# A change to a kernel

A Trainium2 kernel in Tile. Each change is traced through the code before it is run; then its result is given, and at the end why.

## The inputs

From the reference program:

~~~python
D_MODEL = 1024
BATCH = 1
SEQ = 256
DEPTH = 2
A_HEADS = 4
A_DK = 64
A_DV = 64
B_HEADS = 8
B_GROUPS = 2
B_HPG = B_HEADS // B_GROUPS
B_DH = 64
C_HEADS = 4
C_DH = 64
MIX_WIDTH = A_HEADS * A_DV + B_HEADS * B_DH + C_HEADS * C_DH
D_FF = 4 * D_MODEL
ROPE_THETA = 500000.0
ROT_DIM = B_DH // 4
EPS = 1e-6
NEG_BIG = -1e30
POS_BIG = 1e30
TINY = 1e-30
HGRN_CHUNK = 64
CMP_BLOCK = 32
CMP_STRIDE = 16
CMP_HIDDEN = 128
SEL_BLOCK = 64
SEL_TOPK = 16
WINDOW = 512
NSA_QBLOCK = 64
FOX_QBLOCK = 128
IN_SPLIT = (
    A_HEADS * A_DK, A_HEADS * A_DK, A_HEADS * A_DV, A_HEADS * A_DV,
    B_HEADS * B_DH,
    B_GROUPS * B_DH, B_GROUPS * B_DH,
    B_GROUPS * B_DH, B_GROUPS * B_DH,
    B_GROUPS * B_DH, B_GROUPS * B_DH,
    3 * B_HEADS,
    C_HEADS * C_DH, C_HEADS * C_DH, C_HEADS * C_DH, C_HEADS,
)
IN_WIDTH = sum(IN_SPLIT)
kernel_name = "hybrid_hgrn2_nsa_fox_block"
_drawn_inputs = setup_inputs
def setup_inputs(seed: int = 0) -> dict:
    key = jax.random.key(seed)
    ks = jax.random.split(key, 17)
    def nrm(k, shape, scale):
        return jax.random.normal(k, shape, jnp.float32) * scale
    return {
        'x': nrm(ks[0], (BATCH, SEQ, D_MODEL), 1.0),
        'norm1_g': 1.0 + nrm(ks[1], (DEPTH, D_MODEL), 0.02),
        'w_in': nrm(ks[2], (DEPTH, D_MODEL, IN_WIDTH), D_MODEL ** -0.5),
        'hgrn_lb_logits': nrm(ks[3], (DEPTH, A_HEADS * A_DK), 0.1),
        'hgrn_onorm_g': 1.0 + nrm(ks[4], (DEPTH, A_DV), 0.02),
        'nsa_qn_g': 1.0 + nrm(ks[5], (DEPTH, B_DH), 0.02),
        'nsa_kn_g': 1.0 + nrm(ks[6], (DEPTH, B_DH), 0.02),
        'nsa_cmp_pos': nrm(ks[7], (DEPTH, 2, CMP_BLOCK, B_DH), 0.02),
        'nsa_cmp_w1': nrm(ks[8], (DEPTH, 2, CMP_BLOCK * B_DH, CMP_HIDDEN), (CMP_BLOCK * B_DH) ** -0.5),
        'nsa_cmp_w2': nrm(ks[9], (DEPTH, 2, CMP_HIDDEN, B_DH), CMP_HIDDEN ** -0.5),
        'fox_qn_g': 1.0 + nrm(ks[10], (DEPTH, C_DH), 0.02),
        'fox_kn_g': 1.0 + nrm(ks[11], (DEPTH, C_DH), 0.02),
        'fox_fb': 2.0 + nrm(ks[12], (DEPTH, C_HEADS), 0.1),
        'w_o': nrm(ks[13], (DEPTH, MIX_WIDTH, D_MODEL), MIX_WIDTH ** -0.5),
        'norm2_g': 1.0 + nrm(ks[14], (DEPTH, D_MODEL), 0.02),
        'w_up': nrm(ks[15], (DEPTH, D_MODEL, D_FF), D_MODEL ** -0.5),
        'w_down': nrm(ks[16], (DEPTH, D_FF, D_MODEL), D_FF ** -0.5),
    }
def setup_inputs(seed=0):
    import zlib
    import numpy as np
    out = dict(_drawn_inputs(seed))
    spreads = {}
    factors = {'norm1_g': 2.723,
     'hgrn_lb_logits': 4.158,
     'hgrn_onorm_g': 7.522,
     'nsa_qn_g': 8.0,
     'nsa_kn_g': 8.0,
     'nsa_cmp_pos': 8.0,
     'fox_qn_g': 8.0,
     'fox_kn_g': 8.0,
     'fox_fb': 54.576,
     'norm2_g': 5.049}
    for name, (base, spread) in spreads.items():
        noise = np.random.default_rng([zlib.crc32(name.encode()), seed]).standard_normal(out[name].shape)
        drawn = base * np.exp(spread * noise) if base else spread * noise
        out[name] = jnp.asarray(drawn.astype(out[name].dtype))
    for name, factor in factors.items():
        out[name] = (out[name] * factor).astype(out[name].dtype)
    return out
~~~

## The kernel

This version passes the check below. Parts that the changes do not touch are left out, as marked.

~~~python
import math
from contextlib import ExitStack
import numpy as np
import concourse.bass as bass
import concourse.tile as tile
from concourse import mybir
from concourse._compat import with_exitstack
F32 = mybir.dt.float32
F32R = mybir.dt.float32r
U8 = mybir.dt.uint8
AF = mybir.ActivationFunctionType
ALU = mybir.AluOpType
AX = mybir.AxisListType
PSUM = bass.MemoryType.PSUM
P = 128
S = 256
D = 1024
KT = D // P
FF = 4096
DEPTH = 2
DH = 64
EPS = 1e-6
TINY = 1e-30
NEG = -1e30
NCMP = 15
CLAMP = -80.0
THETA = 500000.0
COL = dict(aq=0, af=256, ai=512, ag=768, bq=1024, bkc=1536, bvc=1664, bks=1792, bvs=1920,
           bkw=2048, bvw=2176, bg=2304, cq=2328, ck=2584, cv=2840, cf=3096, end=3100)
CHUNKS = [
# ... lines 31 to 37 left out
    ("q1", [(1280, 1536)]),
    ("vg", [(1920, 2048), (2176, 2304), (2304, 2328), (3096, 3100)]),
    ("cq", [(2328, 2584)]),
    ("ck", [(2584, 2840)]),
    ("cv", [(2840, 3096)]),
]
FIRST = ("cv", "kk", "q0")
ORDER = ("+ag", "+af", "+cmp", "+aq", "kk", "af", "aq", "cmp", "t0", "+vg", "q0", "t1", "t2", "t3", "vg", "b2",
         "b1", "w0", "t4", "w1", "cv", "+ai", "w2", "w3", "ai", "t5", "kc", "b0", "+q1", "q1", "cb0", "t6", "b3",
         "cb1", "pb0", "forget", "a_out", "+ck", "+cq", "ck", "pb1", "cq", "b4", "b5", "b6", "c0", "pb2", "b7",
         "pb3", "c1", "wo0", "pc0", "wo1", "c3", "wo2", "c2", "pc1", "wo3")
WO_LAST = (0, 1, 2, 3)
WBUFS = (5, 6, 5)
SCALE_ACT = (1, 3, 4, 5)
CHUNK_N = {n: sum(b - a for a, b in c) for n, c in CHUNKS}
CHUNK_OFF = {}
_o = 0
for _n, _c in CHUNKS:
    CHUNK_OFF[_n] = _o
    _o += KT * CHUNK_N[_n]
WIN_COLS = _o
C_ID = 0
C_MASK = C_ID + P
C_KCM = C_MASK + 3 * P
C_ROPE = C_KCM + 32
C_ROPEC = C_ROPE + 64
C_BONE = C_ROPEC + 32
C_NEGU = C_BONE + 2
C_HM = C_NEGU + 2 * P
C_CCM = C_HM
C_ONE = C_CCM + 2
C_END = C_ONE + P
V_BQG = 0
V_BKG = 1
V_CQG = 2
V_CKG = 3
V_POS = 4
# ... lines 75 to 77 left out
V_ON = V_BK16 + 16
V_FB = V_ON + 1
V_LB = V_FB + 4
V_G2 = V_LB + 4
V_G1 = V_G2 + KT
V_END = V_G1 + KT
def const_table():
    c = np.zeros((P, C_END + 320), np.float32)
    r = np.arange(P)
    c[:, C_ID:C_ID + P] = np.eye(P)
    c[:, C_MASK + P:C_MASK + 2 * P] = np.where(r[None, :] <= r[:, None], 0.0, NEG)
    n = np.arange(16)
# ... lines 90 to 92 left out
    inv = np.power(np.float32(THETA), -np.arange(0, 16, 2, dtype=np.float32) / np.float32(16)).astype(np.float32)
    def cs(pos):
        a = pos.astype(np.float32)[:, None] * inv[None, :]
        co, si = np.cos(a).astype(np.float32), np.sin(a).astype(np.float32)
        return np.concatenate([co, co, si, si], axis=1)
    for t in range(2):
        c[:, C_ROPE + 32 * t:C_ROPE + 32 * t + 32] = cs(t * P + r)
    for g in range(2):
        c[32 * g:32 * g + NCMP, C_ROPEC:C_ROPEC + 32] = cs(np.arange(NCMP) * 16 + 31)
    c[:64, C_BONE] = 1.0
    c[64:, C_BONE + 1] = 1.0
# ... lines 104 to 110 left out
    c[:, C_CCM] = np.where(r % 32 == 1, -1.0, 0.0)
    c[:, C_ONE:C_ONE + P] = 1.0
    return c
@with_exitstack
def tile_block(ctx: ExitStack, tc: tile.TileContext, x_in, win, wo, wup, wdn, w1, vec, cst, out, dbg=None):
    nc = tc.nc
    V, A, G, PE = nc.vector, nc.scalar, nc.gpsimd, nc.tensor
    dbg = dbg or (lambda name, ap: None)
    A.add_instruction(mybir.InstLoadActFuncSet(
        name=nc.get_next_instruction_name(), act_func_set_id=6, ins=[], outs=[]))
    cpool = ctx.enter_context(tc.tile_pool(name="cpool", bufs=1))
    wpool = ctx.enter_context(tc.tile_pool(name="wpool", bufs=1))
    apool = ctx.enter_context(tc.tile_pool(name="apool", bufs=1))
    pp = ctx.enter_context(tc.tile_pool(name="psum", bufs=1, space=PSUM))
    cnt = [0]
    after = [None]
    last_exp = [None]
    def act_exp(*a, **k):
        if after[0] is None:
            r = A.activation(*a, **k)
        else:
            with tc.issue_after(after[0]):
                r = A.activation(*a, **k)
        last_exp[0] = r.ins
        return r
    def act_sigmoid(*a, **k):
        with tc.issue_after(last_exp[0]):
            return A.activation(*a, **k)
    def T(shape, dt=F32, tag=None, bufs=1, pool=None):
        cnt[0] += 1
        return (pool or apool).tile(shape, dt, name=f"{tag}_{cnt[0]}", tag=tag, bufs=bufs)
    BANKS = {"acc": 2, "pa": 1, "sc": 2, "tr": 2, "pv": 1}
    def bank(tag):
        return T([P, 512], F32, tag, BANKS[tag], pp)
    def s2():
        return T([P, 512], tag="s2", bufs=4)
    def sA():
        return T([P, 512], tag="sA", bufs=3)
    x = T([P, 2, D], tag="x", pool=cpool)
    nc.sync.dma_start(x[:, 0, 0:512], x_in[0:P, 0:512])
    cs = T([P, C_END], tag="cst", pool=cpool)
    nc.sync.dma_start(cs[:, C_ID:C_ID + P], cst[:, C_ID:C_ID + P])
    ident = cs[:, C_ID:C_ID + P]
    hm = T([P, 5, 64], U8, tag="hm", pool=cpool)
    ones_r = T([P, P], F32R, tag="ones_r", pool=cpool)
    Qbd = T([P, 2, 2, S], tag="Qbd", pool=cpool)
    AT = T([P, 8, P], tag="AT", pool=cpool)
    LF = T([P, 2, P], tag="LF", pool=cpool)
    KS = T([P, 2, 512], F32R, tag="KS", pool=cpool)
    KLO = T([P, 1024], F32R, tag="KLO", pool=cpool)
    KC = T([P, 2, 32], F32R, tag="KC", pool=cpool)
    VC = T([96, 2, 192], F32R, tag="VC", pool=cpool)
    PCS = T([P, 8, 96], F32R, tag="PCS", pool=cpool)
    hidT = T([P, 2, 2, 32], tag="hidT", pool=cpool)
    for z in (Qbd, AT, LF, hidT, KC.bitcast(F32), VC.bitcast(F32), PCS.bitcast(F32)):
        G.memset(z, 0.0)
    KLB = KLO[0:64, :].rearrange("p (g n) -> p g n", g=2)
    KLC = KLO[64:128, :].rearrange("p (h t) -> p h t", h=4)
    def load(src, n):
        raw = T([P, 1024], F32, "raw", WBUFS[0], wpool)
        nc.sync.dma_start(raw[:, :n], src)
        return raw
    def load_split(src, n, parts=1):
        raw = load(src, n)
        hi = T([P, 1024], F32R, "whi", WBUFS[1], wpool)
        lo = T([P, 1024], F32R, "wlo", WBUFS[2], wpool)
        for i in range(parts):
            c0 = slice(i * n // parts, (i + 1) * n // parts)
            A.activation(hi[:, c0], raw[:, c0], AF.Copy)
            V.tensor_sub(lo[:, c0], raw[:, c0], hi[:, c0].bitcast(F32))
        return hi, lo
    def mm3(ps, a, w, start, stop):
        (ah, al), (wh, wl) = a, w
        PE.matmul(ps, ah, wh, start=start, stop=False)
        PE.matmul(ps, ah, wl, start=False, stop=False)
        PE.matmul(ps, al, wh, start=False, stop=stop)
    def evac_split(dh, dl, ps):
        A.activation(dh, ps, AF.Copy)
        V.tensor_sub(dl, ps, dh.bitcast(F32))
    def gain_split(dh, dl, ps, gcol):
        A.activation(dh, ps, AF.Copy, scale=gcol)
        V.scalar_tensor_tensor(dl, ps, gcol, dh.bitcast(F32), ALU.mult, ALU.subtract)
    def rsqrt(ss, n, a, b, parts=P, st="n", out=None, rms=None):
        v = T([P, 8], tag=f"rs_v{st}", bufs=2)[:parts, :n]
# ... lines 195 to 197 left out
        if rms is not None:
            for t in range(2):
                V.tensor_scalar(v[:, 4 * t:4 * t + 4], ss[:, 4 * t:4 * t + 4], rms[:, t, a:a + 1], b, ALU.mult, ALU.add)
        elif a is None:
            v = ss
        else:
            V.tensor_scalar(v, ss, a, b, ALU.mult, ALU.add)
        act_exp(y, v, AF.Ln)
        act_exp(y, y, AF.Exp, scale=-0.5)
        V.scalar_tensor_tensor(q, y, -0.5, y, ALU.mult, ALU.mult)
        V.tensor_mul(q, q, v)
        if rms is not None:
            y4 = y.rearrange("p (t h) -> p t h", t=2)
            V.tensor_mul(y4, y4, rms[:, :, 0:1].to_broadcast([P, 2, 4]))
        V.scalar_tensor_tensor(r, q, 1.5, y, ALU.add, ALU.mult)
        return r
    def norm_stats(t):
        junk = T([P, 1024], tag="big0", bufs=4)
        ss = T([P, 4], tag="nss", bufs=4)
        for n in range(2):
            c0 = slice(n * 512, n * 512 + 512)
            A.activation(junk[:, c0], x[:, t, c0], AF.Square, accum_out=ss[:, n:n + 1])
        V.tensor_scalar(ss[:, 2:3], ss[:, 0:1], 1.0 / D, EPS, ALU.mult, ALU.add)
        V.scalar_tensor_tensor(ss[:, 3:4], ss[:, 1:2], 1.0 / D, ss[:, 2:3], ALU.mult, ALU.add)
        return ss[:, 3:4]
    def w_tiles(L, name):
        n = CHUNK_N[name]
        k0 = 0
        for ks in ((4, 4) if n <= 256 else (3, 3, 2)):
            o = CHUNK_OFF[name] + k0 * n
            first = L == 0 and name == FIRST[0] and k0 == 0
            hi, lo = load_split(win[L, :, o:o + ks * n], ks * n, ks if first else 1)
            yield k0, ks, n, hi, lo
            k0 += ks
    def kt_split():
        return [[T([P, 4, S], F32R, "kt4", 6) for _ in range(2)] for _ in range(2)]
    def kt_parts(a, k, sl):
        return a[k // 4][0][:, k % 4, sl], a[k // 4][1][:, k % 4, sl]
    ALL = slice(0, S)
    def gain_splits(a, ks, sl, ps, vt, v0):
        w = (sl.stop - sl.start)
        src = [ps[:, i * w:(i + 1) * w] for i in range(len(ks))]
        for k, p in zip(ks, src):
            A.activation(kt_parts(a, k, sl)[0], p, AF.Copy, scale=vt[:, v0 + k:v0 + k + 1])
        for k, p in zip(ks, src):
            hi, lo = kt_parts(a, k, sl)
            V.scalar_tensor_tensor(lo, p, vt[:, v0 + k:v0 + k + 1], hi.bitcast(F32), ALU.mult, ALU.subtract)
    def begin(L):
        vt = T([P, V_END], tag="vec", bufs=1, pool=cpool)
        if L:
            nc.sync.dma_start(vt, vec[L])
        else:
            nc.sync.dma_start(vt[:, V_G2:], vec[0, :, V_G2:])
        hT = kt_split()
        rms = T([P, 2, 4], tag="rms", bufs=1)
        wg = w_tiles(L, FIRST[0])
        return vt, rms, hT, wg, [next(wg)]
    def norm1(st, t):
        vt, rms, hT, _, _ = st
        for n in range(2):
            ps = bank("tr")
            for b in range(4):
                k = n * 4 + b
                PE.transpose(ps[:, b * P:(b + 1) * P], x[:, t, k * P:(k + 1) * P], ident)
            gain_splits(hT, range(n * 4, n * 4 + 4), slice(t * P, (t + 1) * P), ps, vt, V_G1)
    def norm1_scale(st, t):
        r = rsqrt(norm_stats(t), 1, None, None, out=st[1][:, t, 0:1])
        V.tensor_mul(st[1][:, t, 1:2], r, r)
        V.tensor_scalar(st[1][:, t, 2:3], st[1][:, t, 1:2], 1.0 / DH, None, ALU.mult)
        V.tensor_scalar(st[1][:, t, 3:4], r, -1.0, None, ALU.mult)
# ... lines 268 to 273 left out
    for L in range(DEPTH):
        vt, rms, hT, wg, tile0 = st
        def mm_tok(ps, t, tl, start, stop):
            k0, ks, n, hi, lo = tl
            sl = slice(t * P, (t + 1) * P)
            for k in range(ks):
                kk = k0 + k
                mm3(ps, kt_parts(hT, kk, sl), (hi[:, k * n:(k + 1) * n], lo[:, k * n:(k + 1) * n]),
                    start and kk == 0, stop and kk == KT - 1)
        def proj_tok(name):
            ps = bank("acc")
            for tl in w_tiles(L, name):
                for t in range(2):
                    mm_tok(ps[:, t * 256:(t + 1) * 256], t, tl, t == 0, t == 1)
            return ps
        def proj_feat(name):
            ps = bank("acc")
            for k0, ks, n, hi, lo in w_tiles(L, name):
                for k in range(ks):
                    kk = k0 + k
                    for m in range(2):
                        c0 = k * n + m * P
                        mm3(ps[:, m * S:(m + 1) * S], (hi[:, c0:c0 + P], lo[:, c0:c0 + P]),
                            kt_parts(hT, kk, ALL), kk == 0 and m == 0, kk == KT - 1 and m == 1)
            return ps
        mT = kt_split()
        vA = T([P, 2, 256], tag="m2", bufs=5)
        GA = T([P, 512], tag="m2", bufs=5)
# ... lines 302 to 304 left out
        def a_values(ps):
            for t in range(2):
                A.activation(vA[:, t], ps[:, t * 256:(t + 1) * 256], AF.Copy, scale=rms[:, t, 0:1])
        rowr_ = []
        def rowr():
            if not rowr_:
                ps = bank("tr")
                for t in range(2):
                    dg = s2()[:, 0:P]
                    V.tensor_scalar(dg, ident, rms[:, t, 0:1], None, ALU.mult)
                    PE.matmul(ps[:, t * P:(t + 1) * P], cs[:, C_ONE:C_ONE + P], dg, start=t == 0, stop=t == 1)
                rowr_.append(T([P, S], tag="CC"))
                A.activation(rowr_[0], ps[:, 0:S], AF.Copy)
            return rowr_[0]
        def a_gate(ps):
            y = sA()
            for t in range(2):
                c0 = slice(t * 256, (t + 1) * 256)
                act_sigmoid(y[:, c0], ps[:, c0], AF.Sigmoid, scale=rms[:, t, 0:1])
                V.scalar_tensor_tensor(GA[:, c0], ps[:, c0], rms[:, t, 0:1], y[:, c0], ALU.mult, ALU.mult)
# ... lines 325 to 360 left out
        def a_sigmoids(ps_f):
            a_gate(ready["ag"])
            a_forget(ps_f)
        def a_query(ps_q):
            q0 = sA()
            q0v = q0.rearrange("p (a b) -> p a b", a=2)
            V.scalar_tensor_tensor(q0v, ps_q.rearrange("p (a b) -> p a b", a=2), DH ** -0.5,
                                   rowr()[:, None, :].to_broadcast([P, 2, S]), ALU.mult, ALU.mult)
            V.tensor_mul(qk.rearrange("p a b -> p (a b)"), q0, Kc.rearrange("p a b -> p (a b)"))
            for a in range(2):
                r = slice(64 * a, 64 * a + 64)
                V.tensor_mul(Qbd[r, :, a, :], q0v[r], fT[r])
        th = [fT]
        def a_level(lv):
            Th = th[0]
            h = 1 << lv
# ... lines 377 to 403 left out
        def a_out():
# ... lines 405 to 408 left out
            AO = sA().rearrange("p (a b) -> p a b", a=4)
# ... lines 410 to 426 left out
            oAv = oA.rearrange("p (h d) -> p h d", d=DH)
            V.tensor_mul(oAv, vA.rearrange("p t (h d) -> p (t h) d", d=DH), sd[:, :, None].to_broadcast([P, 8, DH]))
            V.tensor_add(oA, oA, po)
            sq = sA()
            A.activation(sq, oA, AF.Square)
            ss = T([P, 8], tag="ssA", bufs=1)
            V.tensor_reduce(ss, sq.rearrange("p (h d) -> p h d", d=DH), AX.X, ALU.add)
            rs = rsqrt(ss, 8, 1.0 / DH, EPS, st="A")
            V.tensor_mul(oAv, oAv, rs[:, :, None].to_broadcast([P, 8, DH]))
            V.tensor_mul(oA, oA, GA)
            ps = bank("pa")
# ... lines 438 to 443 left out
        def head_norm(ps, nt, nh, a, b, tab=None, parts=P):
            n = nt * nh
            sq = s2()[:parts, :n * DH]
            A.activation(sq, ps, AF.Square)
            ss = T([P, 8], tag="ss", bufs=4)[:parts, :n]
            V.tensor_reduce(ss, sq.rearrange("p (h d) -> p h d", d=DH), AX.X, ALU.add)
            rs = rsqrt(ss, n, a, b, parts, "B", rms=rms if nt == 2 else None)
            xn = s2()[:parts, :n * DH]
            xv = xn.rearrange("p (h d) -> p h d", d=DH)
            V.tensor_mul(xv, ps.rearrange("p (h d) -> p h d", d=DH), rs[:, :, None].to_broadcast([parts, n, DH]))
            if tab is not None:
                x4 = xn.rearrange("p (t h d) -> p t h d", t=nt, d=DH)
                ra = T([P, 2, 4, 16], tag="ra", bufs=1)[:parts, :nt, :nh]
                rb = T([P, 2, 4, 16], tag="rb", bufs=1)[:parts, :nt, :nh]
                V.tensor_mul(ra, x4[:, :, :, 0:16], tab[:, :, 0, :][:, :, None, :].to_broadcast([parts, nt, nh, 16]))
                V.tensor_mul(rb, x4[:, :, :, 0:16], tab[:, :, 1, :][:, :, None, :].to_broadcast([parts, nt, nh, 16]))
                V.tensor_sub(x4[:, :, :, 0:8], ra[:, :, :, 0:8], rb[:, :, :, 8:16])
                V.tensor_add(x4[:, :, :, 8:16], ra[:, :, :, 8:16], rb[:, :, :, 0:8])
            return xn
        def head_transposes(xn, swap=()):
            ptr = bank("tr")
            for i in range(2):
                for j, t in enumerate((1, 0) if i in swap else (0, 1)):
                    PE.transpose(ptr[:, (i * 2 + j) * P:(i * 2 + j + 1) * P],
                                 xn[:, t * 256 + i * P:t * 256 + (i + 1) * P], ident)
            return ptr
        Z = T([P, 2, 2, 144], tag="Z")
        def b_cmp(ps_c):
            pv_ = vt[:, V_POS:V_POS + 32].rearrange("p (w j) -> p w j", w=2)
            for g in range(2):
                G.tensor_copy(Z[:, :, g, P:144], pv_)
                for p in range(2):
                    r = slice(64 * g, 64 * g + 64)
                    src = ps_c[r, :].rearrange("p (w m two) -> p w m two", w=2, two=2)[:, :, :, p]
                    rw = rowr()[r, :].rearrange("p (m two) -> p m two", two=2)[:, :, p]
                    V.tensor_mul(Z[64 * p:64 * p + 64, :, g, 0:P], src, rw[:, None, :].to_broadcast([64, 2, P]))
        def b_keys(ps):
            ptr = head_transposes(head_norm(ps, 2, 4, 2, EPS, tabs["k"]), swap=(0,))
            for g in range(2):
                src = ptr[64 * g:64 * g + 64, :]
                gcol = vt[64 * g:64 * g + 64, V_BKG:V_BKG + 1]
                for i in range(2):
                    A.activation(KS[64 * i:64 * i + 64, g, :], src, AF.Copy, scale=gcol)
                V.scalar_tensor_tensor(KLB[:, g, :], src, gcol, KS[0:64, g, :].bitcast(F32), ALU.mult, ALU.subtract)
        qS = [T([P, 4, S], F32R, "qS", 2) for i in range(2)]
        def b_query(c, ps):
            ptr = head_transposes(head_norm(ps, 2, 4, 1, DH * EPS, tabs["q"]))
            for a in range(2):
                src = ptr[64 * a:64 * a + 64, :].rearrange("p (i t) -> p i t", i=2)
                gcol = vt[64 * a:64 * a + 64, V_BQG:V_BQG + 1]
                dh = qS[a][0:64, 2 * c:2 * c + 2, :]
                A.activation(dh, src, AF.Copy, scale=gcol)
                V.scalar_tensor_tensor(qS[a][64:128, 2 * c:2 * c + 2, :], src, gcol, dh.bitcast(F32),
                                       ALU.mult, ALU.subtract)
        pre_ = []
        def b_compress(w, i):
            if not pre_:
                pre_.append(bank("sc"))
            zf = Z[:, w].rearrange("p g m -> p (g m)")
            raw = load(w1[L, w, :, i * 1024:(i + 1) * 1024], 1024)
            for j8 in range(8):
                j = i * 8 + j8
                PE.matmul(pre_[0][:35, w * P:(w + 1) * P], zf[:, j:j + 273:8], raw[:, j8 * P:(j8 + 1) * P],
                          start=(j == 0), stop=(j == 15))
        def b_compressed():
            pre = pre_[0]
            presb = s2()[:35, 0:256]
            A.activation(presb, pre[:35, 0:256], AF.Copy)
            ph = bank("tr")
            for w in range(2):
                PE.transpose(ph[:, w * 36:w * 36 + 35], presb[:, w * P:(w + 1) * P], cs[0:35, C_ID:C_ID + 35])
            hx = T([P, 2, 2, NCMP], tag="hx")
            for w in range(2):
                pw = ph[:, w * 36:w * 36 + 36]
                bcol = T([P, 1], tag="bcol", bufs=2)
                V.tensor_copy(bcol, pw[:, 16:17])
                V.tensor_scalar(hx[:, w], pw.rearrange("p (g n) -> p g n", g=2)[:, :, 0:NCMP], bcol, None, ALU.add)
            hxf = hx.rearrange("p w g n -> p (w g n)")
            u = T([P, 60], tag="gu")
            V.tensor_mul(u, hxf, hxf)
            V.tensor_scalar(u, u, 0.044715, 1.0, ALU.mult, ALU.add)
            V.tensor_mul(u, u, hxf)
            V.tensor_scalar(u, u, 2.0 * math.sqrt(2.0 / math.pi), CLAMP, ALU.mult, ALU.max)
            act_exp(u, u, AF.Exp, scale=-1.0)
            V.tensor_scalar(u, u, 1.0, None, ALU.add)
            V.reciprocal(u, u)
            V.tensor_mul(hidT[:, :, :, 0:NCMP], hx, u.rearrange("p (w g n) -> p w g n", w=2, g=2))
            pk = bank("sc")
            PE.matmul(pk[0:64, 0:64], hidT[:, 0].rearrange("p g n -> p (g n)"), vt[:, V_W2:V_W2 + 64], start=True, stop=True)
            for g in range(2):
                PE.matmul(pk[0:16, 64 + 64 * g:128 + 64 * g], hidT[:, 1, g, 0:16], vt[:, V_W2 + 64:V_W2 + 128],
                          start=True, stop=True)
            pvv = pk[0:16, 64:192].rearrange("p (g d) -> p g d", g=2)
            A.activation(VC[0:16, :, 64:128], pvv, AF.Copy)
            A.activation(VC[32:48, :, 64:128], pvv, AF.Copy)
            V.tensor_sub(VC[64:80, :, 64:128], pvv, VC[0:16, :, 64:128].bitcast(F32))
            kcn = head_norm(pk[0:64, 0:64], 1, 1, 1.0 / DH, EPS, tbc, 64)
            pkt = bank("tr")
            PE.transpose(pkt[0:64, 0:64], kcn, cs[0:64, C_ID:C_ID + 64])
            src = pkt[0:64, 0:64].rearrange("p (g n) -> p g n", g=2)[:, :, 0:NCMP]
            gcol = vt[0:64, V_BKG:V_BKG + 1]
            for i in range(2):
                r = slice(64 * i, 64 * i + 64)
                A.activation(KC[r, :, 0:NCMP], src, AF.Copy, scale=gcol)
                V.scalar_tensor_tensor(KC[r, :, 16:16 + NCMP], src, gcol, KC[0:64, :, 0:NCMP].bitcast(F32),
                                       ALU.mult, ALU.subtract)
        VS = T([P, 2, 4, DH], tag="VS")
        gate = T([P, 2, 24], tag="gate")
        gv = gate.rearrange("p t (b g h) -> p t b g h", b=3, g=2)
        cfl = T([P, 2, 4], tag="cfl")
        def proj_vals(name):
            ps_v = [bank("acc"), bank("acc")]
            for tl in w_tiles(L, name):
                for t in range(2):
                    mm_tok(ps_v[t][:, :tl[2]], t, tl, True, True)
            return ps_v
        def b_values(ps_v):
            for t in range(2):
                A.activation(VS[:, t].rearrange("p a d -> p (a d)"), ps_v[t][:, 0:256], AF.Copy,
                             scale=rms[:, t, 0:1])
                act_exp(gate[:, t, :], ps_v[t][:, 256:280], AF.Exp, scale=rms[:, t, 3:4])
                V.scalar_tensor_tensor(cfl[:, t, :], ps_v[t][:, 280:284], rms[:, t, 0:1], vt[:, V_FB:V_FB + 4],
                                       ALU.mult, ALU.add)
            gf = gate.rearrange("p t c -> p (t c)")
            V.tensor_scalar(gf, gf, 5.0e34, 1.0, ALU.min, ALU.add)
            V.reciprocal(gf, gf)
        cqS = [T([P, 2, S], F32R, "m2", 5) for i in range(2)]
        CK = T([P, 4, S], F32R, "CK")
        CV = T([P, 2, 4, DH], tag="CV")
        CCh = T([P, S], F32R, "P1", 3)
        CC = T([P, S], F32R, "CC", 1)
        def c_query(ps):
            ptr = head_transposes(head_norm(ps, 2, 4, 1, DH * EPS))
            for a in range(2):
                src = ptr[64 * a:64 * a + 64, :].rearrange("p (i t) -> p i t", i=2)
                gcol = vt[64 * a:64 * a + 64, V_CQG:V_CQG + 1]
                dh = cqS[a][64:128]
                A.activation(dh, src, AF.Copy, scale=gcol)
                V.scalar_tensor_tensor(cqS[a][0:64], src, gcol, dh.bitcast(F32), ALU.mult, ALU.subtract)
        def c_keys(ps):
            ptr = head_transposes(head_norm(ps, 2, 4, 2, EPS))
            ckv = CK.rearrange("p (i a) t -> p a i t", a=2)
            klv = KLC.rearrange("p (i a) t -> p a i t", a=2)
            for a in range(2):
                src = ptr[64 * a:64 * a + 64, :].rearrange("p (i t) -> p i t", i=2)
                gcol = vt[64 * a:64 * a + 64, V_CKG:V_CKG + 1]
                for i in range(2):
                    A.activation(ckv[64 * i:64 * i + 64, a], src, AF.Copy, scale=gcol)
                V.scalar_tensor_tensor(klv[:, a], src, gcol, ckv[64:128, a].bitcast(F32), ALU.mult, ALU.subtract)
        def c_values(ps):
            for t in range(2):
                A.activation(CV[:, t].rearrange("p h d -> p (h d)"), ps[:, t * 256:(t + 1) * 256], AF.Copy,
                             scale=rms[:, t, 0:1])
        def c_forget():
            af_ = cfl.rearrange("p t h -> p (t h)")
            na, w_, d_, z_, l_ = (T([P, 8], tag=f"lf{i}") for i in range(5))
            V.scalar_tensor_tensor(na, af_, -1.0, af_, ALU.mult, ALU.min)
            act_exp(na, na, AF.Exp)
            V.tensor_scalar(w_, na, 1.0, None, ALU.add)
# ... lines 603 to 609 left out
            V.tensor_mul(l_, l_, d_)
            V.scalar_tensor_tensor(l_, af_, 0.0, l_, ALU.min, ALU.subtract)
            lfv = LF.rearrange("p t (h e) -> p t h e", e=32)[:, :, :, 0:2]
            V.tensor_copy(lfv, l_.rearrange("p (t h) -> p t h", t=2)[:, :, :, None].to_broadcast([P, 2, 4, 2]))
            pcs = bank("sc")
            PE.matmul(pcs[:, 0:S], LF[:, 0, :], cs[:, C_NEGU:C_NEGU + S], start=True, stop=False)
            PE.matmul(pcs[:, P:S], LF[:, 1, :], cs[:, C_NEGU:C_NEGU + P], start=False, stop=True)
            A.activation(CCh, pcs[:, 0:S], AF.Copy)
            V.scalar_tensor_tensor(CC, CCh.bitcast(F32), cs[:, C_CCM:C_CCM + 1], pcs[:, 0:S], ALU.mult, ALU.add)
        tri = cs[:, C_MASK + P:C_MASK + 2 * P]
        m_zt = cs[:, C_MASK:C_MASK + 2 * P]
        m_tz = cs[:, C_MASK + P:C_MASK + 3 * P]
        def softmax_part(ps, mask, n, ptile, o, nmx, sm):
            dst = ptile[:, o:o + n]
            V.tensor_tensor_reduce(out=dst, in0=ps, in1=mask, scale=-1.0, scalar=3.0e38,
                                   op0=ALU.add, op1=ALU.min, accum_out=nmx)
            act_exp(dst, dst, AF.Exp, bias=nmx, scale=-1.0, accum_out=sm)
        def scale(p, r, on_act):
            if on_act:
                A.activation(p, p, AF.Copy, scale=r)
            else:
                V.tensor_scalar(p, p, r, None, ALU.mult)
        PCT = [None, None]
        def b_cmp_branch(g):
            ps = bank("sc")
            for j in range(4):
                hd = g * 4 + j
                q_ = qS[hd % 2]
                for t in range(2):
                    sl = slice(t * P, (t + 1) * P)
                    o = (t * 4 + j) * 32
                    PE.matmul(ps[:, o:o + 32], q_[:, hd // 2, sl], KC[:, g, :], start=True, stop=True)
            pc = T([P, 8, 16], tag="pc", bufs=2)
            pcv = pc.rearrange("p (t j) n -> p t j n", t=2)
            psv = ps[:, 0:S].rearrange("p (t j c n) -> p t j c n", t=2, j=4, c=2)
            V.tensor_add(pcv, psv[:, :, :, 0, :],
                         cs[:, C_KCM:C_KCM + 32].rearrange("p (t n) -> p t n", t=2)[:, :, None, :].to_broadcast([P, 2, 4, 16]))
            V.tensor_add(pcv, pcv, psv[:, :, :, 1, :])
            mc = T([P, 8], tag="mc", bufs=2)
            V.tensor_reduce(mc, pc, AX.X, ALU.max)
            V.tensor_scalar(mc, mc, 0.1 * NEG, None, ALU.max)
            V.tensor_sub(pc, pc, mc[:, :, None].to_broadcast([P, 8, 16]))
            act_exp(pc, pc, AF.Exp)
            sc_ = T([P, 8], tag="sc_", bufs=2)
# ... lines 654 to 656 left out
            V.tensor_mul(sc_.rearrange("p (t j) -> p t j", t=2), sc_.rearrange("p (t j) -> p t j", t=2), gv[:, :, 0, g, :])
            V.tensor_mul(pc, pc, sc_[:, :, None].to_broadcast([P, 8, 16]))
            A.activation(PCS[:, :, 0:16], pc, AF.Copy)
            A.activation(PCS[:, :, 64:80], pc, AF.Copy)
            V.tensor_sub(PCS[:, :, 32:48], pc, PCS[:, :, 0:16].bitcast(F32))
            pct = T([96, 4, S], F32R, "PCT", 2)
            for i in range(2):
                ptc = bank("tr")
                for e_ in range(2):
                    for t in range(2):
                        PE.transpose(ptc[0:96, (e_ * 2 + t) * P:(e_ * 2 + t + 1) * P],
                                     PCS[:, t * 4 + i * 2 + e_, :].bitcast(F32), ident)
                A.activation(pct[:, 2 * i:2 * i + 2, :].rearrange("p a b -> p (a b)"), ptc[0:96, :], AF.Copy)
            PCT[g] = pct
        def pv_evac(po, kt):
            evac_split(*kt_parts(mT, kt, ALL), po[:, 0:S])
        PT = {}
        def head_b(g, j):
            hd = g * 4 + j
            pair, par = hd // 2, hd % 2
            pt_ = T([P, 768], tag="big0", bufs=4)
            nmx = T([P, 4], tag="nmx", bufs=4)
            sm = T([P, 4], tag="sm", bufs=4)
            for t, c0, n in ((0, P, 256), (1, 0, 512)):
                ps = bank("sc")
                sl = slice(t * P, (t + 1) * P)
                PE.matmul(ps[:, :n], qS[par][:, pair, sl], KS[:, g, c0:c0 + n], start=True, stop=False)
                PE.matmul(ps[:, :n], qS[par][0:64, pair, sl], KLB[:, g, c0:c0 + n], start=False, stop=True)
                w = n // 2
                for b, m in enumerate((tri, tri) if t == 0 else (m_tz, m_zt)):
                    i = 2 * t + b
                    softmax_part(ps[:, b * w:b * w + w], m, w, pt_, 256 * t + b * w, nmx[:, i:i + 1], sm[:, i:i + 1])
            r = T([P, 4], tag="rr", bufs=4)
            V.reciprocal(r, sm)
            rv = r.rearrange("p (t b) -> p t b", t=2)
            V.tensor_mul(rv, rv, gv[:, :, 1:3, g, j])
            for i, (o, n) in enumerate(((0, P), (P, P), (256, 256), (512, 256))):
                scale(pt_[:, o:o + n], r[:, i:i + 1], i in SCALE_ACT)
            ps0 = bank("tr")
            for i, o in enumerate((0, 384, P, 512)):
                PE.transpose(ps0[:, i * P:(i + 1) * P], pt_[:, o:o + P], ident)
            p0 = T([P, 2, S], tag="P0", bufs=3)
            A.activation(p0.rearrange("p b t -> p (b t)"), ps0, AF.Copy)
            ps1 = bank("tr")
            for i, o in enumerate((256, 640)):
                PE.transpose(ps1[:, i * P:(i + 1) * P], pt_[:, o:o + P], ident)
            p1 = T([P, 2, P], tag="P1", bufs=3)
            A.activation(p1.rearrange("p b t -> p (b t)"), ps1[:, 0:S], AF.Copy)
            PT[hd] = (p0, p1)
        def pv_b(g, jj):
            po = bank("pv")
            def cmp_out(e_):
                PE.matmul(po[:, 0:S], VC[:, g, 64 - 64 * e_:192 - 64 * e_], PCT[g][:, jj * 2 + e_, :],
                          start=(e_ == 0), stop=(e_ == 1))
            cmp_out(0)
            for e_ in range(2):
                o = po[64 * e_:64 * e_ + 64, :]
                p0, p1 = PT[g * 4 + jj * 2 + e_]
                for bi in range(2):
                    PE.matmul(o[:, 0:S], VS[:, 0, bi * 2 + g, :], p0[:, bi, :], start=False, stop=False)
                for bi in range(2):
                    PE.matmul(o[:, P:S], VS[:, 1, bi * 2 + g, :], p1[:, bi, :], start=False, stop=False)
            cmp_out(1)
            pv_evac(po, 2 + g * 2 + jj)
        PTC = {}
        def head_c(hd):
            u_, e_ = hd // 2, hd % 2
            pt_ = T([P, 768], tag="big0", bufs=4)
            nmx = T([P, 4], tag="nmx", bufs=4)
            sm = T([P, 4], tag="sm", bufs=4)
            for t in range(2):
                n = P * (t + 1)
                sl = slice(t * P, (t + 1) * P)
                ps = bank("sc")
                PE.matmul(ps[:, :n], cqS[e_][:, u_, sl], CK[:, hd, 0:n], start=True, stop=False)
                PE.matmul(ps[:, :n], cqS[e_][64:128, u_, sl], KLC[:, hd, 0:n], start=False, stop=False)
                PE.matmul(ps[:, :n], ones_r[32 * hd:32 * hd + 2, :], CC[32 * hd:32 * hd + 2, 0:n], start=False, stop=True)
                softmax_part(ps[:, :n], tri if t == 0 else m_zt, n, pt_, t * P, nmx[:, t:t + 1], sm[:, t:t + 1])
            r = T([P, 4], tag="rr", bufs=4)
            V.reciprocal(r[:, 0:2], sm[:, 0:2])
            for t, (o, n) in enumerate(((0, P), (P, 256))):
                scale(pt_[:, o:o + n], r[:, t:t + 1], t + 4 in SCALE_ACT)
            ps0 = bank("tr")
            for i in range(3):
                PE.transpose(ps0[:, i * P:(i + 1) * P], pt_[:, i * P:(i + 1) * P], ident)
            p0 = T([P, 2, S], tag="P0", bufs=3)
            p0f = p0.rearrange("p b t -> p (b t)")
            A.activation(p0f[:, 0:384], ps0[:, 0:384], AF.Copy)
            PTC[hd] = p0f
        def pv_c(u_):
            po = bank("pv")
            for e_ in range(2):
                hd = u_ * 2 + e_
                o = po[64 * e_:64 * e_ + 64, :]
                PE.matmul(o[:, 0:S], CV[:, 0, hd, :], PTC[hd][:, 0:S], start=True, stop=False)
                PE.matmul(o[:, P:S], CV[:, 1, hd, :], PTC[hd][:, S:S + P], start=False, stop=True)
            pv_evac(po, 6 + u_)
        def wo_tile(n, i, ps, first, last):
            o = (n * 4 + i) * 1024
            hi, lo = load_split(wo[L, :, o:o + 1024], 1024)
            for k in range(2):
                for t in range(2):
                    sl = slice(t * P, (t + 1) * P)
                    mm3(ps[t], kt_parts(mT, 2 * i + k, sl),
                        (hi[:, k * 512:(k + 1) * 512], lo[:, k * 512:(k + 1) * 512]),
                        first and k == 0, last and k == 1)
        tls = [tile0 + list(wg)]
        norm1(st, 1)
        norm1_scale(st, 1)
        for n_ in FIRST[1:]:
            tls.append(list(w_tiles(L, n_)))
        if L == 0:
            nc.sync.dma_start(vt[:, 0:V_G2], vec[0, :, 0:V_G2])
            nc.sync.dma_start(cs[:, P:C_END], cst[:, P:C_END])
            hm_raw = s2()
            nc.sync.dma_start(hm_raw[:, 0:320], cst[:, C_END:C_END + 320])
            V.tensor_copy(hm.rearrange("p a b -> p (a b)"), hm_raw[:, 0:320])
            V.tensor_copy(ones_r, cs[:, C_ONE:C_ONE + P])
        pss = [bank("acc"), bank("acc"), bank("pv")]
        tls = [(ps, tl) for ps, lst in zip(pss, tls) for tl in lst]
        lead = 2 if L == 0 else len(tls)
        for i in range(len(tls) + lead):
            for t, j in ((0, i), (1, i - lead)):
                if 0 <= j < len(tls):
                    ps, tl = tls[j]
                    mm_tok(ps[:, t * 256:(t + 1) * 256], t, tl, t == 0, t == 1)
        rowr()
        tabs = {}
        for nm, c16 in (("q", V_BQ16), ("k", V_BK16)):
            tb = T([P, 2, 2, 16], tag="tab" + nm, bufs=1)
            G.tensor_tensor(tb, cs[:, C_ROPE:C_ROPE + 64].rearrange("p (t c d) -> p t c d", t=2, c=2),
                            vt[:, c16:c16 + 16][:, None, None, :].to_broadcast([P, 2, 2, 16]), ALU.mult)
            tabs[nm] = tb
        tbc = T([64, 1, 2, 16], tag="tabc")
        G.tensor_tensor(tbc[:, 0], cs[0:64, C_ROPEC:C_ROPEC + 32].rearrange("p (c d) -> p c d", c=2),
                        vt[0:64, V_BK16:V_BK16 + 16][:, None, :].to_broadcast([64, 2, 16]), ALU.mult)
        pn = []
        def wo_step(i):
            if not pn:
                pn.extend((bank("acc"), bank("acc")))
            n_wo[0] += 1
            wo_tile(0, i, pn, n_wo[0] == 1, n_wo[0] == 4)
        n_wo = [0]
        ready = dict(zip(FIRST, pss))
        chunk = {
            "ag": (proj_tok, None), "ai": (proj_tok, a_values), "af": (proj_feat, a_sigmoids), "aq": (proj_feat, a_query),
            "cmp": (proj_feat, b_cmp), "kk": (proj_tok, b_keys), "q0": (proj_tok, lambda ps: b_query(0, ps)),
            "q1": (proj_tok, lambda ps: b_query(1, ps)), "cq": (proj_tok, c_query), "ck": (proj_tok, c_keys),
            "cv": (proj_tok, c_values), "vg": (proj_vals, b_values),
        }
        step = {
            "t": a_level, "w": lambda i: b_compress(i // 2, i % 2), "kc": b_compressed, "a_out": a_out,
            "cb": b_cmp_branch, "b": lambda i: head_b(i // 4, i % 4), "pb": lambda i: pv_b(i // 2, i % 2),
            "c": head_c, "pc": pv_c, "forget": c_forget, "wo": wo_step,
        }
        for name in ORDER:
            if name[0] == "+":
                ready[name[1:]] = chunk[name[1:]][0](name[1:])
            elif name in chunk:
                chunk[name][1](ready[name])
            elif name[-1].isdigit():
                step[name[:-1]](int(name[-1]))
            else:
                step[name]()
        hT = kt_split()
        for n in range(2):
            c0 = slice(n * 512, n * 512 + 512)
            if n == 1:
                pn = [bank("pa"), bank("pv")]
                for k, i in enumerate(WO_LAST):
                    wo_tile(1, i, pn, k == 0, k == 3)
            for t in range(2):
                V.tensor_add(x[:, t, c0], x[:, t, c0], pn[t])
            for p in range(2):
                ps = bank("tr")
# ... lines 832 to 843 left out
        def up(b):
# ... lines 845 to 847 left out
            for i in range(4):
                o = b * 4096 + i * 1024
                hi, lo = load_split(wup[L, :, o:o + 1024], 1024)
                for k in range(2):
                    kk = i * 2 + k
                    for m in range(4):
                        c0 = slice(k * 512 + m * P, k * 512 + m * P + P)
                        mm3(pu[m // 2][:, (m % 2) * S:(m % 2) * S + S], (hi[:, c0], lo[:, c0]),
                            kt_parts(hT, kk, ALL), kk == 0 and m % 2 == 0, kk == KT - 1 and m % 2 == 1)
            for i in range(2):
                rl = s2()
                A.activation(rl, pu[i], AF.Relu)
                V.tensor_mul(rl, rl, rl)
# ... lines 861 to 863 left out
        def mm_down(t, n, w, u, i, first, last):
            hi, lo = w
            sl = slice(t * P, (t + 1) * P)
            c0 = slice(n * 512, n * 512 + 512)
            mm3(po4[t][n], (u[0][:, i, sl], u[1][:, i, sl]), (hi[:, c0], lo[:, c0]), first, last)
        def finish(t):
            for n in range(2):
                c0 = slice(n * 512, n * 512 + 512)
                V.scalar_tensor_tensor(x[:, t, c0], po4[t][n], rs2[t], x[:, t, c0], ALU.mult, ALU.add)
                if L == DEPTH - 1:
                    nc.sync.dma_start(out[t * P:(t + 1) * P, c0], x[:, t, c0])
# ... lines 875 to 905 left out
def pack(i):
# ... lines 907 to 919 left out
    w1 = np.ascontiguousarray(np.asarray(i["nsa_cmp_w1"]).reshape(DEPTH, 2, 16, P, P).transpose(0, 1, 3, 2, 4)
                              .reshape(DEPTH, 2, P, 2048))
    vec = np.zeros((DEPTH, P, V_END), f)
    def col(dst, g, rot):
        c = np.ones((DEPTH, 2, DH), f)
        lo = 16 if rot else 0
        c[:, :, lo:] = np.asarray(g)[:, None, lo:]
        vec[:, :, dst] = c.reshape(DEPTH, P)
# ... lines 928 to 936 left out
    vec[:, :, V_ON] = np.tile(np.asarray(i["hgrn_onorm_g"]), (1, 2))
# ... lines 938 to 944 left out
def kernel(**inputs):
# ... lines 946 to 949 left out
    ap = {k: nc.dram_tensor(f"in_{k}_dram", v.shape, mybir.dt.from_np(v.dtype), kind="ExternalInput").ap()
          for k, v in arrs.items()}
    out = nc.dram_tensor("out_0_dram", (S, D), F32, kind="ExternalOutput").ap()
# ... lines 953 to 958 left out
~~~

## The check

Each version is built for the chip and then run in the instruction-level simulator with its race detector on. The run must end, and the outputs must be finite and agree with the reference within bounds. A version can fail by a data race, a semaphore race, a deadlock, NaN or inf, wrong values, a read of memory that it has not written, or a refusal by the build. The simulator fills memory that was never written with NaN and refuses most reads of bytes that still belong to an earlier tile. Tile gives a tile its slot at its first write; tiles of one tag take their slots in the order in which the code first writes them, while other ready work may be reordered; a deadlock over slots is found when the kernel is built. The race detector takes semaphore waits and drains, with what follows from them, as order. Queue order serves between TensorE's matmuls and transposes, except in the row-tile case below; on another engine it does not order a compute instruction's write after an earlier compute instruction's read, whatever the distance. It also counts as data races, when nothing orders them, two engines on one PSUM bank and 32-partition quadrant, reads included; two matmuls from different row tiles of one tiling mode into one bank and quadrant; and two Pool instructions in which different Q7 cores both read or both write the same 16 partitions, the cores being counted from each operand's start partition. A wait on an engine's compute instruction covers its earlier compute instructions. Most reads of SBUF or PSUM bytes last written under another tensor's name are refused, padding included.

## Change 1, to the kernel above

~~~diff
--- before.py
+++ after.py
@@ -47,7 +47,7 @@
          "cb1", "pb0", "forget", "a_out", "+ck", "+cq", "ck", "pb1", "cq", "b4", "b5", "b6", "c0", "pb2", "b7",
          "pb3", "c1", "wo0", "pc0", "wo1", "c3", "wo2", "c2", "pc1", "wo3")
 WO_LAST = (0, 1, 2, 3)
-WBUFS = (5, 6, 5)
+WBUFS = (4, 6, 5)
 SCALE_ACT = (1, 3, 4, 5)
 CHUNK_N = {n: sum(b - a for a, b in c) for n, c in CHUNKS}
 CHUNK_OFF = {}
@@ -152,20 +152,22 @@
     nc.sync.dma_start(cs[:, C_ID:C_ID + P], cst[:, C_ID:C_ID + P])
     ident = cs[:, C_ID:C_ID + P]
     hm = T([P, 5, 64], U8, tag="hm", pool=cpool)
-    ones_r = T([P, P], F32R, tag="ones_r", pool=cpool)
+    sel_r = T([P, 4], F32R, tag="sel_r", pool=cpool)
     Qbd = T([P, 2, 2, S], tag="Qbd", pool=cpool)
     AT = T([P, 8, P], tag="AT", pool=cpool)
     LF = T([P, 2, P], tag="LF", pool=cpool)
     KS = T([P, 2, 512], F32R, tag="KS", pool=cpool)
-    KLO = T([P, 1024], F32R, tag="KLO", pool=cpool)
+    KLB = T([P, 2, 512], F32R, tag="KLB", pool=cpool)
+    KLC = T([P, 4, S], F32R, tag="KLC", pool=cpool)
     KC = T([P, 2, 32], F32R, tag="KC", pool=cpool)
     VC = T([96, 2, 192], F32R, tag="VC", pool=cpool)
     PCS = T([P, 8, 96], F32R, tag="PCS", pool=cpool)
     hidT = T([P, 2, 2, 32], tag="hidT", pool=cpool)
-    for z in (Qbd, AT, LF, hidT, KC.bitcast(F32), VC.bitcast(F32), PCS.bitcast(F32)):
+    for z in (Qbd, AT, LF, hidT, KC.bitcast(F32), VC.bitcast(F32), PCS.bitcast(F32), KLB[64:128].bitcast(F32),
+              KLC[0:64].bitcast(F32), sel_r.bitcast(F32)):
         G.memset(z, 0.0)
-    KLB = KLO[0:64, :].rearrange("p (g n) -> p g n", g=2)
-    KLC = KLO[64:128, :].rearrange("p (h t) -> p h t", h=4)
+    for h_ in range(4):
+        G.memset(sel_r[32 * h_:32 * h_ + 2, h_:h_ + 1].bitcast(F32), 1.0)
     def load(src, n):
         raw = T([P, 1024], F32, "raw", WBUFS[0], wpool)
         nc.sync.dma_start(raw[:, :n], src)
@@ -484,7 +486,7 @@
                 gcol = vt[64 * g:64 * g + 64, V_BKG:V_BKG + 1]
                 for i in range(2):
                     A.activation(KS[64 * i:64 * i + 64, g, :], src, AF.Copy, scale=gcol)
-                V.scalar_tensor_tensor(KLB[:, g, :], src, gcol, KS[0:64, g, :].bitcast(F32), ALU.mult, ALU.subtract)
+                V.scalar_tensor_tensor(KLB[0:64, g, :], src, gcol, KS[0:64, g, :].bitcast(F32), ALU.mult, ALU.subtract)
         qS = [T([P, 4, S], F32R, "qS", 2) for i in range(2)]
         def b_query(c, ps):
             ptr = head_transposes(head_norm(ps, 2, 4, 1, DH * EPS, tabs["q"]))
@@ -496,21 +498,23 @@
                 V.scalar_tensor_tensor(qS[a][64:128, 2 * c:2 * c + 2, :], src, gcol, dh.bitcast(F32),
                                        ALU.mult, ALU.subtract)
         pre_ = []
-        def b_compress(w, i):
+        raw1 = []
+        def b_compress(i):
             if not pre_:
                 pre_.append(bank("sc"))
-            zf = Z[:, w].rearrange("p g m -> p (g m)")
-            raw = load(w1[L, w, :, i * 1024:(i + 1) * 1024], 1024)
-            for j8 in range(8):
-                j = i * 8 + j8
-                PE.matmul(pre_[0][:35, w * P:(w + 1) * P], zf[:, j:j + 273:8], raw[:, j8 * P:(j8 + 1) * P],
-                          start=(j == 0), stop=(j == 15))
+            if i % 2 == 0:
+                raw1[:] = [load(w1[L, w, :, i * 512:i * 512 + 1024], 1024) for w in range(2)]
+            for j4 in range(4):
+                j, c0 = i * 4 + j4, (i % 2 * 4 + j4) * P
+                for w in range(2):
+                    PE.matmul(pre_[0][64 * w:64 * w + 35, 0:P], Z[:, w].rearrange("p g m -> p (g m)")[:, j:j + 273:8],
+                              raw1[w][:, c0:c0 + P], start=(j == 0), stop=(j == 15))
         def b_compressed():
             pre = pre_[0]
             presb = s2()[:35, 0:256]
-            A.activation(presb, pre[:35, 0:256], AF.Copy)
             ph = bank("tr")
             for w in range(2):
+                A.activation(presb[:, w * P:(w + 1) * P], pre[64 * w:64 * w + 35, 0:P], AF.Copy)
                 PE.transpose(ph[:, w * 36:w * 36 + 35], presb[:, w * P:(w + 1) * P], cs[0:35, C_ID:C_ID + 35])
             hx = T([P, 2, 2, NCMP], tag="hx")
             for w in range(2):
@@ -583,7 +587,7 @@
         def c_keys(ps):
             ptr = head_transposes(head_norm(ps, 2, 4, 2, EPS))
             ckv = CK.rearrange("p (i a) t -> p a i t", a=2)
-            klv = KLC.rearrange("p (i a) t -> p a i t", a=2)
+            klv = KLC[64:128].rearrange("p (i a) t -> p a i t", a=2)
             for a in range(2):
                 src = ptr[64 * a:64 * a + 64, :].rearrange("p (i t) -> p i t", i=2)
                 gcol = vt[64 * a:64 * a + 64, V_CKG:V_CKG + 1]
@@ -681,7 +685,7 @@
                 ps = bank("sc")
                 sl = slice(t * P, (t + 1) * P)
                 PE.matmul(ps[:, :n], qS[par][:, pair, sl], KS[:, g, c0:c0 + n], start=True, stop=False)
-                PE.matmul(ps[:, :n], qS[par][0:64, pair, sl], KLB[:, g, c0:c0 + n], start=False, stop=True)
+                PE.matmul(ps[:, :n], qS[par][:, pair, sl], KLB[:, g, c0:c0 + n], start=False, stop=True)
                 w = n // 2
                 for b, m in enumerate((tri, tri) if t == 0 else (m_tz, m_zt)):
                     i = 2 * t + b
@@ -709,13 +713,11 @@
                 PE.matmul(po[:, 0:S], VC[:, g, 64 - 64 * e_:192 - 64 * e_], PCT[g][:, jj * 2 + e_, :],
                           start=(e_ == 0), stop=(e_ == 1))
             cmp_out(0)
-            for e_ in range(2):
-                o = po[64 * e_:64 * e_ + 64, :]
-                p0, p1 = PT[g * 4 + jj * 2 + e_]
-                for bi in range(2):
-                    PE.matmul(o[:, 0:S], VS[:, 0, bi * 2 + g, :], p0[:, bi, :], start=False, stop=False)
-                for bi in range(2):
-                    PE.matmul(o[:, P:S], VS[:, 1, bi * 2 + g, :], p1[:, bi, :], start=False, stop=False)
+            for bi in range(2):
+                for t in range(2):
+                    for e_ in range(2):
+                        PE.matmul(po[64 * e_:64 * e_ + 64, t * P:S], VS[:, t, bi * 2 + g, :],
+                                  PT[g * 4 + jj * 2 + e_][t][:, bi, :], start=False, stop=False)
             cmp_out(1)
             pv_evac(po, 2 + g * 2 + jj)
         PTC = {}
@@ -729,8 +731,8 @@
                 sl = slice(t * P, (t + 1) * P)
                 ps = bank("sc")
                 PE.matmul(ps[:, :n], cqS[e_][:, u_, sl], CK[:, hd, 0:n], start=True, stop=False)
-                PE.matmul(ps[:, :n], cqS[e_][64:128, u_, sl], KLC[:, hd, 0:n], start=False, stop=False)
-                PE.matmul(ps[:, :n], ones_r[32 * hd:32 * hd + 2, :], CC[32 * hd:32 * hd + 2, 0:n], start=False, stop=True)
+                PE.matmul(ps[:, :n], cqS[e_][:, u_, sl], KLC[:, hd, 0:n], start=False, stop=False)
+                PE.matmul(ps[:, :n], sel_r[:, hd:hd + 1].to_broadcast([P, P]), CC[:, 0:n], start=False, stop=True)
                 softmax_part(ps[:, :n], tri if t == 0 else m_zt, n, pt_, t * P, nmx[:, t:t + 1], sm[:, t:t + 1])
             r = T([P, 4], tag="rr", bufs=4)
             V.reciprocal(r[:, 0:2], sm[:, 0:2])
@@ -745,11 +747,11 @@
             PTC[hd] = p0f
         def pv_c(u_):
             po = bank("pv")
-            for e_ in range(2):
-                hd = u_ * 2 + e_
-                o = po[64 * e_:64 * e_ + 64, :]
-                PE.matmul(o[:, 0:S], CV[:, 0, hd, :], PTC[hd][:, 0:S], start=True, stop=False)
-                PE.matmul(o[:, P:S], CV[:, 1, hd, :], PTC[hd][:, S:S + P], start=False, stop=True)
+            for t in range(2):
+                for e_ in range(2):
+                    hd = u_ * 2 + e_
+                    PE.matmul(po[64 * e_:64 * e_ + 64, t * P:S], CV[:, t, hd, :], PTC[hd][:, t * S:t * P + S],
+                              start=t == 0, stop=t == 1)
             pv_evac(po, 6 + u_)
         def wo_tile(n, i, ps, first, last):
             o = (n * 4 + i) * 1024
@@ -771,7 +773,6 @@
             hm_raw = s2()
             nc.sync.dma_start(hm_raw[:, 0:320], cst[:, C_END:C_END + 320])
             V.tensor_copy(hm.rearrange("p a b -> p (a b)"), hm_raw[:, 0:320])
-            V.tensor_copy(ones_r, cs[:, C_ONE:C_ONE + P])
         pss = [bank("acc"), bank("acc"), bank("pv")]
         tls = [(ps, tl) for ps, lst in zip(pss, tls) for tl in lst]
         lead = 2 if L == 0 else len(tls)
@@ -805,7 +806,7 @@
             "cv": (proj_tok, c_values), "vg": (proj_vals, b_values),
         }
         step = {
-            "t": a_level, "w": lambda i: b_compress(i // 2, i % 2), "kc": b_compressed, "a_out": a_out,
+            "t": a_level, "w": b_compress, "kc": b_compressed, "a_out": a_out,
             "cb": b_cmp_branch, "b": lambda i: head_b(i // 4, i % 4), "pb": lambda i: pv_b(i // 2, i % 2),
             "c": head_c, "pc": pv_c, "forget": c_forget, "wo": wo_step,
         }
~~~

### Trace

1. Hunks in order.
- `WBUFS`: tag "raw" goes from 5 to 4 slots.
- cpool: `ones_r` becomes `sel_r` [128,4]; `KLO` becomes `KLB` [128,2,512] and `KLC` [128,4,256]; new Pool memsets on `KLB[64:128]`, `KLC[0:64]`, `sel_r`, then four memsets of 1.0 into `sel_r`.
- `b_keys`: writes `KLB[0:64, g, :]`.
- `b_compress`: two raw tiles per even step; outputs at partitions 0:35 and 64:99 of one "sc" bank, columns 0:128.
- `b_compressed`: two ScalarE copies out of `pre`.
- `c_keys`: `klv` is `KLC[64:128]`.
- `head_b`: second matmul with K=128.
- `pv_b`, `pv_c`: loops reordered in bank "pv".
- `head_c`: K=128 with `KLC`; stationary operand a broadcast of `sel_r`.
- The copy into `ones_r` is removed; step "w" maps to `b_compress`.

2. Space per partition. `KLO` 4096 B goes, `KLB` and `KLC` add 8192 B, `ones_r` 512 B goes, `sel_r` adds 16 B plus padding, one raw slot of 4096 B goes. The net is about −500 B.

3. Pool memsets on `sel_r`. First `G.memset(sel_r.bitcast(F32), 0.0)` over partitions 0..127. Then `G.memset(sel_r[32 * h_:32 * h_ + 2, h_:h_ + 1].bitcast(F32), 1.0)` for h_=0..3: start partitions 0, 32, 64, 96, columns 0, 1, 2, 3.
The Trainium skill, "GPSIMD Engine Reference", states that core k serves its own 16 partitions and that consecutive Pool instructions are no barrier between the cores. The check counts cores from each operand's start partition. In the full memset, partitions 32..47 belong to core 2, 64..79 to core 4, 96..111 to core 6. In the small memsets, started at 32, 64 and 96, the writer counts as core 0.
Do different cores then write the same 16 partitions? For h_=1, 2, 3 yes, against the full memset. For h_=0 both are core 0.

4. Is that pair ordered? The full memset zeroes `sel_r[32:34, 1:2]` and the small one rewrites those very bytes. This is a write after write on one tile, and Tile tracks such pairs through the tile's access history and supplies the semaphores. The dependency therefore exists; whether the wait is emitted between two instructions of the same engine does not appear in the printed lines. Among the small memsets the partition groups 0, 32, 64, 96 are distinct.

5. The rule speaks of the same 16 partitions, so neighbours on other tiles need a look. The list runs `PCS` (start 0), `KLB[64:128]` (start 64), `KLC[0:64]` (start 0), `sel_r` (start 0). The `KLB` memset has counted cores 0..3 on partitions 64..127, where `PCS`, `KC` and `sel_r` memsets have cores 4..7. These are different tiles with different bytes, and no data dependency joins them. A data race is two accesses to the same memory; with disjoint bytes there is no conflict unless the rule is applied by partition alone. The Trainium skill does not say that writes to separate tensors by separate cores conflict. The suspicion stays open, as a possibility only.

6. Later Pool neighbours: `G.tensor_copy(Z[:, :, g, P:144], pv_)` and the `tabs`, `tbc` products all start at partition 0 and touch none of the new tiles. The removed `V.tensor_copy(ones_r, ...)` carried a wait on the `cs` load; `rowr` reads `cs[:, C_ONE:C_ONE + P]` itself and gets its own dependency.

7. `head_b` values. `qS[a][0:64]` holds q hi, `[64:128]` q lo. `KLB[0:64]` is k lo from `b_keys`, `KLB[64:128]` zero from the memset. The product is q_hi·k_lo + q_lo·0, the former value. All 128×2×512 elements are written under the name `KLB`: rows 0:64 for g=0,1 at step "kk", before "b2".

8. `head_c` values. `cqS[a][64:128]` is hi, `[0:64]` lo. `KLC[0:64]` is zero, `KLC[64:128]` is written through `klv[:, a]` for a=0,1, i=0,1, so four heads × 256 columns. The sum equals q_hi·k_lo.
Third matmul: column hd of `sel_r` is 1 at rows 32hd, 32hd+1 and 0 elsewhere, so each output row gets CC[32hd] + CC[32hd+1]. All 128 rows of `CC` are now read; `V.scalar_tensor_tensor(CC, CCh..., pcs[:, 0:S], ...)` writes all of them, and `LF` is zero outside its used columns, so the extra rows are finite zeros. Lines of `c_forget` and `const_table` are left out.

9. Is `sel_r[:, hd:hd + 1].to_broadcast([P, P])` legal as a stationary operand? Its partition dimension steps one row, its free step is 0 with count 128. The Trainium skill, "TensorE: Matmul & The Clock Gate", gives a column step range of −1,023 to 1,024 for fast weight load, which includes 0. For float32r the Trainium skill does not say more. A float32r operand written only through a float32 view also occurs here; the values 0.0 and 1.0 are exact. A refusal is possible but no printed rule forces it.

10. `b_compress` indices. i=0 loads columns 0:1024 for both w; j=0..3, c0=0..384. i=1: no load, j=4..7, c0=512..896. i=2 loads 1024:2048; j=8..11, c0=0..384. i=3: j=12..15, c0 up to 896+128=1024. Global column j·128 matches in each case. `zf[:, j:j + 273:8]` gives 35 columns, last index 15+272=287 of 288.
Written-bits: w=0 writes partitions 0..34, quadrants 0 and 1; w=1 writes 64..98, quadrants 2 and 3. The Trainium skill, "PSUM — Partial Sum Buffer", states that a first matmul clears bits only on the quadrants it writes, so the start at j=0, w=1 leaves group w=0 intact. Both have K=128, one row tile.

11. Raw slots, 4 in all. ORDER: "w0" takes two, held to "w1"; only "t4" lies between. "+ai" loads two tiles freed by their splits. "w2" takes two, freed in "w3". At most two are held across steps, by matmuls that need `Z` ("cmp", earlier) and the "sc" bank as before. The splits that free raw slots wait on "whi" and "wlo" slots, whose counts are unchanged; a full "wlo" stalls later loads until earlier matmuls finish, which need no later raw tile. No cycle forms.

12. `b_compressed`: ScalarE reads `pre[0:35]` then `pre[64:99]` into `presb` partitions 0:35; start 64 is a quadrant boundary. Both reads are on one engine and follow the matmuls of that tile through Tile's bank tracking.

13. `pv_b`: `cmp_out(0)` starts over all partitions, columns 0:256. For t=0 the output is 0:256 with `p0[:, bi, :]` 256 wide; for t=1 128:256 with `p1[:, bi, :]` 128 wide. The same eight products are added.
`pv_c`: t=0 reads `PTC[:, 0:256]`, start on quadrants 0-1 (e_=0), then 2-3 (e_=1), disjoint. t=1 reads 256:384 into columns 128:256 and accumulates. Shapes agree.

14. Weighing. Indices, values, written-bits, space and slots close. The riskiest new accesses are the Pool memsets at start partitions 32, 64 and 96: `sel_r` is rewritten by a differently counted core, closed by the tile dependency on `G.memset(z, 0.0)`, and `KLB[64:128]` shares partitions but no bytes with its neighbours. A race there would be met at the start of the run; a refusal of the zero-step float32r operand would come earlier still. Neither is certain from the printed lines, so the forecast is a pass with real doubt.

Verdict before the run: it passes the check (chance of passing: 60 in 100).

### Result

The version passed the check. It also gave the right result on a Trainium2 chip.

## Why change 1 passed

A near version failed with a data race:

~~~text
PsumBankConflict: PSUM bank conflict (core 0): PE WRITE(tr_193_1080) and the earlier PE WRITE(tr_193_1080) both use PSUM bank 1, partitions 0-31, and nothing orders them: the earlier instruction is PE instruction #535 and engine PE is only synchronized with PE instructions through #530. PSUM collision: two Tensor Engine matmuls from different row tiles (stationary operands at SBUF partitions 0 and 64, tiling mode 64x128) write the same PSUM bank quadrant (partitions 0-127 and 0-127) without ordering. The PE array runs different row tiles of one tiling mode concurrently; on trn2 this is NRT error 1004 (PSUM_COLLISION) at 4 or more fp32 columns per matmul and silently wrong sums at 1-2 columns [cut]
~~~

From that version to this one:

~~~diff
--- before.py
+++ after.py
@@ -512,10 +512,9 @@
         def b_compressed():
             pre = pre_[0]
-            presb = s2()[:, 0:P]
+            presb = s2()[:35, 0:256]
             ph = bank("tr")
             for w in range(2):
-                r = slice(64 * w, 64 * w + 35)
-                A.activation(presb[r], pre[r, 0:P], AF.Copy)
-                PE.transpose(ph[:, w * 36:w * 36 + 35], presb[r], cs[r, C_ID + 64 * w:C_ID + 64 * w + 35])
+                A.activation(presb[:, w * P:(w + 1) * P], pre[64 * w:64 * w + 35, 0:P], AF.Copy)
+                PE.transpose(ph[:, w * 36:w * 36 + 35], presb[:, w * P:(w + 1) * P], cs[0:35, C_ID:C_ID + 35])
             hx = T([P, 2, 2, NCMP], tag="hx")
             for w in range(2):
~~~

The most fragile place is `b_compressed`, because the new `b_compress` leaves the two results at PSUM partitions 0:35 and 64:99. Both transposes write one "tr" bank, `ph[:, 0:35]` and `ph[:, 36:71]`, on partitions 0-127. The rule comes from the message and agrees with the Trainium skill, "PSUM — Partial Sum Buffer": TensorE writes from different row tiles of one tiling mode may not share a bank and quadrant without ordering, and queue order does not provide it.

The near version copied into `presb[r]` with `r = slice(64 * w, 64 * w + 35)`. Its stationary operands therefore started at partitions 0 and 64, which matches "partitions 0 and 64, tiling mode 64x128" in the message. The message names a tile of tag "tr", `tr_193_1080`, the tag of `ph`, and no other lines differ between the two versions, so the two writes it reports are these two transposes. The message states that the chip gives error 1004 from 4 columns up; each transpose writes 35. The near version on a chip: not run.

This version has the line `A.activation(presb[:, w * P:(w + 1) * P], pre[64 * w:64 * w + 35, 0:P], AF.Copy)`. ScalarE moves w=1 down to partitions 0:35, so both transposes read `presb` and `cs[0:35, C_ID:C_ID + 35]` from partition 0, one row tile, as in the kernel before the change.

The trace in hindsight. The forecast was right. Step 12 noted both copies landing in `presb` partitions 0:35, the protective fact, but never tested the two transposes into `ph` against the row-tile rule; step 14 ranked the Pool memsets as riskiest instead. Step 5 took the wrong test when it argued from disjoint bytes, and step 14 repeated it: the check's Pool rule goes by different Q7 cores on the same 16 partitions and does not ask for shared bytes. Separate tiles therefore do not clear the `KLB[64:128]` memset, and what orders it against its neighbours is not in the printed lines. Step 6 used the same test: that the later Pool instructions touch none of the new tiles does not clear them against the memsets started at partitions 32, 64 and 96. The other steps hold. Step 4 rested on builder behaviour that is not printed, step 8 on left-out lines of `c_forget` and `const_table`. The pass settles the doubts of steps 4, 5 and 9 for the check: no race on `sel_r` or `KLB[64:128]`, no refusal of the zero-step float32r operand. The chip run gave the right result with them as well.

To carry over. When a change spreads matmul results over PSUM partitions 0 and 64 and later transposes them into one bank, check the start partition of each transpose's SBUF operands: with 64 rows or fewer, starts 0 and 64 are different row tiles, which in one tiling mode and one bank and quadrant queue order does not keep apart.
